# A change to a kernel

A Trainium2 kernel in Tile for eight cores. Each change is traced through the code before it is run; then its result is given, and at the end why.

## The inputs

From the reference program:

~~~python
D_MODEL = 1024
BATCH = 1
SEQ = 512
DEPTH = 2
SSM_WIDTH = D_MODEL // 2
SSM_GROUP = 16
SSM_GROUPS = SSM_WIDTH // SSM_GROUP
SSM_STATE = 64
SSM_DT_MIN = 1e-3
SSM_DT_MAX = 1e-1
RET_HEADS = 4
RET_QK_DIM = D_MODEL // 16
RET_V_DIM = 2 * RET_QK_DIM
RET_QK_WIDTH = RET_HEADS * RET_QK_DIM
RET_V_WIDTH = RET_HEADS * RET_V_DIM
RET_CHUNK = 128
RET_THETA = 10000.0
ATT_HEADS = 8
ATT_HEAD_DIM = 64
ATT_WIDTH = ATT_HEADS * ATT_HEAD_DIM
MOBA_BLOCK = 256
MOBA_TOPK = 3
ATT_Q_CHUNK = 128
ROPE_THETA = 500000.0
ROPE_DIM = ATT_HEAD_DIM // 4
N_BRANCH = 3
FFN_HIDDEN = 2816
CONV_WIDTH = 3
NORM_EPS = 1e-6
NEG_INF = -1e30
IN_SPLITS = [SSM_WIDTH, RET_QK_WIDTH, RET_QK_WIDTH, RET_V_WIDTH, RET_V_WIDTH,
             ATT_WIDTH, ATT_WIDTH, ATT_WIDTH, N_BRANCH * D_MODEL]
N_IN = sum(IN_SPLITS)
kernel_name = "hybrid_s5_retention_moba_convffn"
~~~

The reference program's inputs, by name, type and shape, before any split over the cores:

~~~text
x: bfloat16 [1, 512, 1024]
norm1_g: bfloat16 [2, 1024]
w_in: bfloat16 [2, 1024, 6656]
ssm_lambda_re: bfloat16 [2, 32, 64]
ssm_lambda_im: bfloat16 [2, 32, 64]
ssm_log_dt: bfloat16 [2, 32]
ssm_b_re: bfloat16 [2, 32, 64, 16]
ssm_b_im: bfloat16 [2, 32, 64, 16]
ssm_c_re: bfloat16 [2, 32, 16, 64]
ssm_c_im: bfloat16 [2, 32, 16, 64]
ssm_d: bfloat16 [2, 512]
ssm_w_glu: bfloat16 [2, 512, 512]
ret_gn_g: bfloat16 [2, 512]
attn_qn_g: bfloat16 [2, 64]
attn_kn_g: bfloat16 [2, 64]
w_br_ssm: bfloat16 [2, 512, 1024]
w_br_ret: bfloat16 [2, 512, 1024]
w_br_att: bfloat16 [2, 512, 1024]
w_o: bfloat16 [2, 1024, 1024]
norm2_g: bfloat16 [2, 1024]
ffn_w_up: bfloat16 [2, 1024, 5632]
ffn_conv_w: bfloat16 [2, 3, 5632]
ffn_conv_b: bfloat16 [2, 5632]
ffn_w_down: bfloat16 [2, 2816, 1024]
~~~

## The kernel

This version passes the check below. Parts that the changes do not touch are left out, as marked.

~~~python
import contextlib
import math
import numpy as np
import ml_dtypes
import concourse.bass as bass
import concourse.tile as tile
from concourse import mybir
F32 = mybir.dt.float32
F16 = mybir.dt.float16
BF16 = mybir.dt.bfloat16
ALU = mybir.AluOpType
ACTF = mybir.ActivationFunctionType
AXX = mybir.AxisListType.X
D = 1024
L = 512
NL = 2
EPS = 1e-6
NCHUNK = 2
T = L // NCHUNK
TH = T // 2
NT = T // 128
CS = 8
NH = TH // CS
NN = T // CS
FT = [(0, 128), (128, 128), (256, 96)]
MAGIC = 1.5 * 2.0 ** 23
TAGS = {"E": "B", "O": "C", "F": "D", "G": "A"}
STAG = {"junk": "q1", "r1": "q1", "r2": "q2", "BSP": "fng", "fnr2": "fnr", "fkr2": "fkr"}
TWO = {"p", "pts", "pr", "dgp", "mx", "sm", "vm", "rsq", "fth", "fgb", "fa1"}
# ... lines 30 to 98 left out
def kernel(tc, ins, outs):
    nc = tc.nc
    pid = nc.partition_id()
    Kernel(tc, nc, ins, outs, pid).run()
def weave(*gens):
    gens = list(gens)
    while gens:
        for g in list(gens):
            try:
                next(g)
            except StopIteration:
                gens.remove(g)
class Kernel:
    def __init__(self, tc, nc, ins, outs, pid):
        self.tc, self.nc, self.ins, self.outs, self.pid = tc, nc, ins, outs, pid
# ... lines 114 to 126 left out
    def mm(self, ch, shape=(128, 512), dt=F32):
        return self.pmm.tile(list(shape), dt, name=f"mm{ch}", tag=f"mm{ch}")
    def sc(self, shape=(128, 512), dt=F32):
        return self.psc.tile(list(shape), dt, name="sc", tag="sc")
    def st(self, ch, shape=(128, 512), dt=F32):
        return self.pst.tile(list(shape), dt, name=f"st{ch}", tag=f"st{ch}")
    def tmp(self, tag, shape, dt=F32):
        return self.tp.tile(list(shape), dt, name=tag, tag=tag, bufs=1 if tag in ("rb0", "rb1") else (2 if tag in TWO else NCHUNK))
    def stmp(self, tag, shape, dt=F32):
        return self.sup.tile(list(shape), dt, name=tag, tag=STAG.get(tag, tag))
    def act(self, out, in_, func, **kw):
        return self.nc.scalar.activation(out, in_, func, **kw)
    def stt(self, out, in0, scalar, in1, op0, op1):
        return self.nc.vector.scalar_tensor_tensor(out, in0, scalar, in1, op0, op1)
    def tt(self, out, a, b, op, eng=None):
        return (eng or self.nc.vector).tensor_tensor(out, a, b, op)
    def ts(self, out, a, s1, s2, op0, op1=None, eng=None):
        if op1 is None:
            return (eng or self.nc.vector).tensor_scalar(out, a, s1, None, op0)
        return (eng or self.nc.vector).tensor_scalar(out, a, s1, s2, op0, op1)
    def body(self):
        nc, cp = self.nc, self.cp
        f16, b16, f32, decay = _tables()
        df16 = nc.inline_tensor(f16, name="cf16")
        self.df16 = df16
        db16 = nc.inline_tensor(b16, name="cb16")
        df32 = nc.inline_tensor(f32, name="cf32")
        ddec = nc.inline_tensor(decay, name="cdec")
        n16 = f16.shape[1]
        self.x0tok = []
        for ch in range(NCHUNK):
            self.x0tok.append(self.ap.tile([128, NT, D], BF16, name=f"x0tok{ch}", tag=f"evB{ch}"))
        self.cb = cp.tile([128, 256], BF16, name="cb")
        nc.scalar.dma_start(out=self.cb[:], in_=db16[:, :])
        self.c16 = cp.tile([128, n16], F16, name="c16")
        nc.scalar.dma_start(out=self.c16[:, 1024:n16], in_=df16[:, 1024:n16])
        self.load_x0(0)
        self.c32 = cp.tile([128, f32.shape[1]], F32, name="c32")
        self.x0own = cp.tile([128, 4, 128], BF16, name="x0own")
        self.decay = cp.tile([128, L], F32, name="decay")
        c = self.c16
        self.COS, self.SIN = c[:, 0:512], c[:, 512:1024]
        self.PERM, self.ID16 = c[:, 1024:1152], c[:, 1152:1280]
        self.SWAP, self.NSWAP, self.ID2 = c[:, 1280:1408], c[:, 1408:1536], c[:, 1536:1664]
        self.IDB, self.MASK = self.cb[:, 0:128], self.cb[:, 128:256]
        self.ID32 = self.c32[:, 0:128]
        m = self.c32[:, 128:224]
        self.KIDX, self.NIDX, self.GM = m[:, 0:9], m[:, 9:25], m[:, 73:77]
        self.SGN, self.GQK = m[:, 77:78], m[:, 78:80]
        self.IDD = self.c32[:, 224:288]
        self.ones = cp.tile([128, 1], BF16, name="ones")
        nc.vector.memset(self.ones[:], 1.0)
        self.nhalf = cp.tile([128, 8], F32, name="nhalf")
        nc.vector.memset(self.nhalf[:], -0.5)
        wp = self.wp
        self.GP = wp.tile([128, 9, 320], F16, name="GP")
        self.BSP = wp.tile([128, 576], F16, name="BSP")
        self.KB = wp.tile([128, 8, 128], F16, name="KB")
        self.GLU = wp.tile([128, 8, 128], BF16, name="glu")
        self.W = [dict() for _ in range(NL)]
        self.S = {}
        self.load_small()
        nc.scalar.dma_start(out=self.c32[:], in_=df32[:, :])
        self.load_proj(0, lambda: self.load_x0(1))
        nc.sync.dma_start(out=self.decay[:], in_=ddec[bass.ds(self.pid, 1)].rearrange("o p f -> (o p) f"))
        nc.sync.dma_start(
            out=self.x0own[:],
            in_=self.ins["x"][0].rearrange("(a p) d -> p a d", p=128)[:, :, bass.ds(self.pid * 128, 128)],
        )
        self.load_glu(0)
        self.load_mid(0)
        self.load_ffn(0)
        self.prep_vec()
        self.prep_x0(0)
        self.norm0(0)
        self.prep_x0(1)
        self.norm0(1)
        self.prep_vec2()
        self.prep_tab()
        self.prep_small(0)
        weave(self.proj_qkv(0, 0))
        self.prep_ssm(0)
        self.retgate(0, 0)
        weave(self.attention(0, 0), self.gates(0, 0), self.ssm(0, 0))
        weave(self.retention(0, 0), self.proj_qkv(0, 1))
        self.prep_res()
        self.glu(0, 0)
        self.retgate(0, 1)
        weave(self.ssm(0, 1), self.attention(0, 1))
        self.merge(0, 0)
        self.load_proj(1)
        weave(self.retention(0, 1), self.gates(0, 1))
        self.wo(0, 0)
        self.glu(0, 1)
        self.prep_conv(0)
        self.merge(0, 1)
        self.load_glu(1)
        self.load_mid(1)
        self.load_ffn(1)
        self.norm(0, 0, "D")
        self.wo(0, 1)
        self.ffn(0, 0)
        self.norm(0, 1, "D")
        self.prep_ssm(1)
        self.prep_small(1)
        self.reduce(0, 0)
        self.norm(1, 0, "F")
        self.ffn(0, 1)
        self.reduce(0, 1)
        self.phase1(1, 0)
        self.norm(1, 1, "F")
        self.glu(1, 0)
        weave(self.ssm(1, 1), self.proj_qkv(1, 1))
        self.merge(1, 0)
        self.retgate(1, 1)
        self.wo(1, 0)
        weave(self.attention(1, 1), self.gates(1, 1))
        weave(self.retention(1, 1))
        self.norm(1, 0, "D")
        self.prep_conv(1)
        self.glu(1, 1)
        self.merge(1, 1)
        self.wo(1, 1)
        self.ffn(1, 0)
        self.norm(1, 1, "D")
        self.reduce(1, 0)
        self.ffn(1, 1)
        self.reduce(1, 1)
    def phase1(self, l, ch):
        weave(self.ssm(l, ch), self.proj_qkv(l, ch))
        self.retgate(l, ch)
        weave(self.attention(l, ch), self.gates(l, ch))
        weave(self.retention(l, ch))
    def mid(self, l, ch):
        self.glu(l, ch)
        self.merge(l, ch)
        self.wo(l, ch)
    def load_x0(self, ch):
        for a in range(NT):
            r = (ch * NT + a) * 128
            eng = self.nc.scalar if a == 1 and ch == 0 else self.nc.sync
            eng.dma_start(out=self.x0tok[ch][:, a, :], in_=self.ins["x"][0][r : r + 128, :])
    def load_proj(self, l, after=None):
        nc, pid = self.nc, self.pid
        w = self.W[l]
        src = self.ins["w_in"][l].rearrange("(k p) c -> p k c", p=128)
        def seg(name, width, parts, eng=nc.sync):
            t = self.wp.tile([128, 8, width], BF16, name=f"{name}{l}", tag=name)
            for o, off, n in parts:
                eng.dma_start(out=t[:, :, o : o + n], in_=src[:, :, bass.ds(off, n)])
            w[name] = t
        hp = pid * 64
        hh = (pid // 2) * 64
        other = (pid // 2) * 256 + 64 - pid * 64
        seg("wq", 128, [(0, hp + 2048, 64), (64, hh + 512, 64)])
        seg("wk", 128, [(0, hp + 2560, 64), (64, hh + 768, 64)])
        seg("wv", 192, [(0, hp + 3072, 64), (64, hp + 1024, 64), (128, other + 1024, 64)])
        if after is not None:
            after()
            nc.sync.dma_start(out=self.c16[:, 0:1024], in_=self.df16[:, 0:1024])
        seg("wu", 64, [(0, hp, 64)])
        seg("wgr", 64, [(0, hp + 1536, 64)])
        seg("wgt", 384, [(b * 128, pid * 128 + 3584 + b * 1024, 128) for b in range(3)])
    def load_small(self):
        nc, pid, ins = self.nc, self.pid, self.ins
        wp = self.wp
        g, e = nc.gpsimd, nc.scalar
        pg = wp.tile([12, 128], BF16, name="pg")
        g.dma_start(out=pg[0:8, :], in_=ins["norm1_g"][0].rearrange("(k p) -> k p", p=128))
        pl = wp.tile([24, 128], BF16, name="pl")
        for i, nm in enumerate(("ssm_lambda_re", "ssm_lambda_im")):
            e.dma_start(out=pl[i * 8 : i * 8 + 8, 0:64], in_=ins[nm].rearrange("l g p -> (l g) p"))
        ldt = wp.tile([128, 2, 4], BF16, name="ldt")
        g.dma_start(out=ldt[:], in_=ins["ssm_log_dt"][:, :].partition_broadcast(128))
        for i, nm in enumerate(("ssm_d", "ret_gn_g", "attn_qn_g", "attn_kn_g")):
            g.dma_start(out=pl[16 + 2 * i : 18 + 2 * i, 0:64], in_=ins[nm][:, :])
        ba1 = wp.tile([128, 8, 16], BF16, name="ba1")
        ba2 = wp.tile([128, 8, 16], BF16, name="ba2")
        bre = ins["ssm_b_re"].rearrange("l g p h -> p (l g) h")
        bim = ins["ssm_b_im"].rearrange("l g p h -> p (l g) h")
        g.dma_start(out=ba1[0:64], in_=bre)
        g.dma_start(out=ba1[64:128], in_=bim)
        g.dma_start(out=ba2[0:64], in_=bim)
        g.dma_start(out=ba2[64:128], in_=bre)
        cn = wp.tile([64, 2, 2, 64], BF16, name="cn")
        g.dma_start(out=cn[:, :, 0, :], in_=ins["ssm_c_re"].rearrange("l g h p -> (g h) l p"))
        g.dma_start(out=cn[:, :, 1, :], in_=ins["ssm_c_im"].rearrange("l g h p -> (g h) l p"))
        g.dma_start(out=pg[8:10, :], in_=ins["norm2_g"][:, bass.ds(pid * 128, 128)])
        g.dma_start(out=pg[10:12, :], in_=ins["norm1_g"][:, bass.ds(pid * 128, 128)])
        g.memset(self.GP[:], 0.0)
        g.memset(self.BSP[:], 0.0)
        g.memset(self.KB[:], 0.0)
        g.memset(self.GLU[:], 0.0)
        cw = wp.tile([4, 2, 2, 352], BF16, name="cw")
        for h in range(2):
            sl = bass.ds(pid * 352 + h * 2816, 352)
            g.dma_start(out=cw[0:3, :, h, :], in_=ins["ffn_conv_w"].rearrange("l j c -> j l c")[:, :, sl])
            g.dma_start(out=cw[3:4, :, h, :], in_=ins["ffn_conv_b"][:, :].unsqueeze(0)[:, :, sl])
        self.P = dict(pg=pg, pl=pl, ldt=ldt, cn=cn, ba1=ba1, ba2=ba2, cw=cw)
    def load_glu(self, l):
        nc, ins, glu = self.nc, self.ins, self.GLU
        gsrc = ins["ssm_w_glu"][l].rearrange("(r p) c -> p r c", p=64)
        nc.sync.dma_start(out=glu[0:64, :, 0:64], in_=gsrc)
        nc.sync.dma_start(out=glu[64:128, :, 64:128], in_=gsrc)
    def load_mid(self, l):
        nc, pid, ins, wp = self.nc, self.pid, self.ins, self.wp
        w = self.W[l]
        wra = wp.tile([128, 8, 128], BF16, name=f"wra{l}", tag="wra")
        nc.sync.dma_start(out=wra[0:64], in_=ins["w_br_ret"][l].rearrange("(r p) c -> p r c", p=64))
        nc.sync.dma_start(out=wra[64:128], in_=ins["w_br_att"][l].rearrange("(r p) c -> p r c", p=64))
        ws = wp.tile([128, 8, 128], BF16, name=f"ws{l}", tag="ws")
        ssrc = ins["w_br_ssm"][l].rearrange("(r p) c -> p r c", p=64)
        nc.sync.dma_start(out=ws[0:64], in_=ssrc)
        nc.sync.dma_start(out=ws[64:128], in_=ssrc)
        wo = wp.tile([128, 8, 128], BF16, name=f"wo{l}", tag="wo")
        nc.sync.dma_start(out=wo[:], in_=ins["w_o"][l].rearrange("(r p) c -> p r c", p=128))
        w.update(glu=self.GLU, wra=wra, ws=ws, wo=wo)
    def load_ffn(self, l):
        nc, pid, ins, wp = self.nc, self.pid, self.ins, self.wp
        w = self.W[l]
        src = ins["ffn_w_up"][l].rearrange("(k p) c -> p k c", p=128)
        up = wp.tile([128, 8, 704], BF16, name=f"up{l}", tag="up")
        for h in range(2):
            for k in range(0, 8, 4):
                nc.sync.dma_start(
                    out=up[:, k : k + 4, h * 352 : h * 352 + 352],
                    in_=src[:, k : k + 4, bass.ds(pid * 352 + h * 2816, 352)],
                )
        dn = wp.tile([128, 3, 1024], BF16, name=f"dn{l}", tag="dn")
        for i, (o, n) in enumerate(FT):
            nc.sync.dma_start(out=dn[0:n, i, :], in_=ins["ffn_w_down"][l][o : o + n, :])
        w.update(up=up, dn=dn)
    def prep_vec(self):
        nc, wp = self.nc, self.wp
        ps = self.st(0, (128, 12), BF16)
        nc.tensor.transpose(ps[:, 0:8], self.P["pg"][0:8], self.IDB[0:8, 0:8])
        pg = wp.tile([128, 8], F32, name="pgc")
        nc.vector.tensor_copy(pg[:], ps[:, 0:8])
        self.pg = pg
    def prep_vec2(self):
        nc, wp, P = self.nc, self.wp, self.P
        pl = P["pl"]
        nc.vector.tensor_copy(pl[:, 64:128], pl[:, 0:64])
        ps = self.st(1, (128, 40), BF16)
        nc.tensor.transpose(ps[:, 0:24], pl[:], self.IDB[0:24, 0:24])
        nc.tensor.transpose(ps[:, 24:36], P["pg"][:], self.IDB[0:12, 0:12])
        pc = wp.tile([128, 36], F32, name="pc")
        nc.vector.tensor_copy(pc[:], ps[:, 0:36])
        self.pc = pc
        for l in range(NL):
            w = self.W[l]
            w["g2"] = pc[:, 32 + l : 33 + l]
            w["g1n"] = pc[:, 35:36]
            w["dcol"], w["gn"] = pc[:, 16 + l : 17 + l], pc[:, 18 + l : 19 + l]
    def prep_small(self, l):
        nc, wp = self.nc, self.wp
        w, pc = self.W[l], self.pc
        gq = wp.tile([128, 2], F32, name=f"gq{l}")
        nc.vector.tensor_copy(gq[:], self.GQK)
        self.tt(gq[0:64, 0:1], pc[0:64, 20 + l : 21 + l], self.GQK[0:64, 0:1], ALU.mult)
        self.tt(gq[0:64, 1:2], pc[0:64, 22 + l : 23 + l], self.GQK[0:64, 1:2], ALU.mult)
        for src, tn in ((self.COS, "rtc"), (self.SIN, "rts")):
            t = wp.tile([128, 2, L], F16, name=f"{tn}{l}", tag=tn)
            for i in range(2):
                self.ts(t[:, i, :], src, gq[:, i : i + 1], None, ALU.mult)
            w[tn] = t
    def prep_conv(self, l):
        nc, wp = self.nc, self.wp
        w = self.W[l]
        pcw = self.st(1, (128, 6, 4), BF16)
        cwc = wp.tile([128, 6, 4], F32, name=f"cwc{l}")
        for h in range(2):
            for i, (o, n) in enumerate(FT):
                nc.tensor.transpose(pcw[0:n, i * 2 + h, :], self.P["cw"][:, l, h, o : o + n], self.IDB[0:4, 0:4])
        nc.vector.tensor_copy(cwc[:, 0:4, :], pcw[:, 0:4, :])
        nc.vector.tensor_copy(cwc[0:96, 4:6, :], pcw[0:96, 4:6, :])
        w["cwc"] = cwc
        hb = wp.tile([128, 3], F32, name=f"hb{l}")
        for i, (o, n) in enumerate(FT):
            self.ts(hb[0:n, i : i + 1], cwc[0:n, 2 * i, 3:4], 0.5, None, ALU.mult)
        w["hb"] = hb
        dg = wp.tile([128, 6, 3, 128], F16, name=f"dg{l}", tag="dg")
        for i, (o, n) in enumerate(FT):
            for h in range(2):
                for j in range(3):
                    self.ts(dg[0:n, i * 2 + h, j, 0:n], self.ID16[0:n, 0:n], cwc[0:n, i * 2 + h, j : j + 1], None, ALU.mult)
        w["dg"] = dg
    def prep_x0(self, ch):
        nc = self.nc
        if ch == 0:
            self.ss0 = self.cp.tile([128, 4], F32, name="ss0")
            self.x0T = []
            self.xres = []
        junk = self.stmp("junk", (128, D), BF16)
        xt = self.x0tok[ch]
        for a in range(NT):
            self.act(junk[:], xt[:, a, :], ACTF.Square, accum_out=self.ss0[:, ch * NT + a : ch * NT + a + 1])
        o = self.ap.tile([128, 8, T], F16, name=f"x0T{ch}", tag=f"evD{ch}")
        for k in range(0, 8, 2):
            ps = self.mm(ch, (128, 2, NT, 128), BF16)
            for q in range(2):
                for a in range(NT):
                    nc.tensor.transpose(ps[:, q, a, :], xt[:, a, (k + q) * 128 : (k + q + 1) * 128], self.IDB)
            for q in range(2):
                g = self.pg[:, k + q : k + q + 1]
                src = ps[:, q].rearrange("p a t -> p (a t)")
                if ch:
                    self.act(o[:, k + q, :], src, ACTF.Copy, scale=g)
                else:
                    self.ts(o[:, k + q, :], src, g, None, ALU.mult)
        self.x0T.append(o)
    def prep_res(self):
        nc = self.nc
        for ch in range(NCHUNK):
            ps = self.mm(ch, (128, NT, 128), BF16)
            for a in range(NT):
                nc.tensor.transpose(ps[:, a, :], self.x0own[:, ch * NT + a, :], self.IDB)
            t = self.ap.tile([128, T], F32, name=f"xres0_{ch}", tag=f"xF{ch}")
            self.act(t[:], ps[:].rearrange("p a t -> p (a t)"), ACTF.Copy)
            self.xres.append(t)
    def frac_sincos(self, turns, shape, s_out, c_out, pre, eng):
        r = self.stmp(pre + "r", shape)
        self.ts(r[:], turns, MAGIC, MAGIC, ALU.add, ALU.subtract, eng=eng)
        f = self.stmp(pre + "f", shape)
        self.tt(f[:], turns, r[:], ALU.subtract, eng=eng)
        g = self.stmp(pre + "g", shape)
        self.ts(g[:], f[:], 0.25, None, ALU.add, eng=eng)
        r2 = self.stmp(pre + "r2", shape)
        self.ts(r2[:], g[:], MAGIC, MAGIC, ALU.add, ALU.subtract, eng=eng)
        self.tt(g[:], g[:], r2[:], ALU.subtract, eng=eng)
        tp = 2.0 * math.pi * (1.0 - 1e-7)
        self.act(s_out, f[:], ACTF.Sin, scale=tp)
        self.act(c_out, g[:], ACTF.Sin, scale=tp)
    def prep_tab(self):
        nc, wp, P = self.nc, self.wp, self.P
        tt, ts, stmp = self.tt, self.ts, self.stmp
        pool = nc.gpsimd
        lam = self.pc
        lre, lim = lam[:, 0:8], lam[:, 8:16]
        dt = stmp("dt", (128, 8))
        self.act(dt[:], P["ldt"][:].rearrange("p l g -> p (l g)"), ACTF.Exp)
        ar = stmp("ar", (128, 8))
        tt(ar[:], lre, dt[:], ALU.mult)
        th = stmp("th", (128, 8))
        self.stt(th[:], lim, 1.0 / (2.0 * math.pi), dt[:], ALU.mult, ALU.mult)
        rr = stmp("thr", (128, 8))
        ts(rr[:], th[:], MAGIC, MAGIC, ALU.add, ALU.subtract)
        tt(th[:], th[:], rr[:], ALU.subtract)
        th8 = stmp("th8", (128, 8))
        ts(th8[:], th[:], 8.0, None, ALU.mult)
        rr8 = stmp("thr8", (128, 8))
        ts(rr8[:], th8[:], MAGIC, MAGIC, ALU.add, ALU.subtract)
        tt(th8[:], th8[:], rr8[:], ALU.subtract)
        bk = [128, 9, 8]
        kx = self.KIDX.unsqueeze(2).to_broadcast(bk)
        mag = stmp("mag", bk)
        tt(mag[:], ar[:].unsqueeze(1).to_broadcast(bk), kx, ALU.mult)
        self.act(mag[:], mag[:], ACTF.Exp)
        b25 = [128, 25, 8]
        ang = stmp("ang", b25)
        tt(ang[:, 0:9], th[:].unsqueeze(1).to_broadcast(bk), kx, ALU.mult)
        b16 = [128, 16, 8]
        tt(ang[:, 9:25], th8[:].unsqueeze(1).to_broadcast(b16), self.NIDX.unsqueeze(2).to_broadcast(b16), ALU.mult)
        sk, ck = stmp("sk", b25), stmp("ck", b25)
        self.frac_sincos(ang[:], b25, sk[:], ck[:], "fk", nc.vector)
        bn = [128, 8, 64]
        ts(sk[:, 9:25], sk[:, 9:25], self.SGN, None, ALU.mult, eng=pool)
        COSN = wp.tile(bn, F32, name="COSN")
        SINN = wp.tile(bn, F32, name="SINN")
        bo = [128, 8, 8, 8]
        def lo(t):
            return t[:, 9:17].rearrange("p n g -> p g n").unsqueeze(2).to_broadcast(bo)
        def hi(t):
            return t[:, 17:25].rearrange("p n g -> p g n").unsqueeze(3).to_broadcast(bo)
        def v4(t):
            return t[:].rearrange("p g (a b) -> p g a b", b=8)
        p1 = stmp("fnf", bn)
        tt(v4(p1), lo(ck), hi(ck), ALU.mult, eng=pool)
        p2 = stmp("fng", bn)
        tt(v4(p2), lo(sk), hi(sk), ALU.mult, eng=pool)
        tt(COSN[:], p1[:], p2[:], ALU.subtract, eng=pool)
        p3 = stmp("fnf", bn)
        tt(v4(p3), lo(ck), hi(sk), ALU.mult, eng=pool)
        p4 = stmp("fng", bn)
        tt(v4(p4), lo(sk), hi(ck), ALU.mult, eng=pool)
        tt(SINN[:], p3[:], p4[:], ALU.add, eng=pool)
        RHO = wp.tile(bn, F32, name="RHO")
        rho = wp.tile([128, 8], F32, name="rho")
        nc.vector.tensor_copy(rho[:], mag[:, 8, :])
        pool.tensor_copy(RHO[:], rho[:].unsqueeze(2).to_broadcast(bn))
        for ch in range(NCHUNK):
            pool.memset(RHO[:, :, ch * NN], 0.0)
        lr, li = wp.tile(bk, F32, name="lr"), wp.tile(bk, F32, name="li")
# ... lines 520 to 526 left out
        nr = stmp("nr", (128, 8))
        ts(nr[:], lr[:, 1, :], 1.0, None, ALU.subtract)
        wr, wi = wp.tile([128, 8], F32, name="wr"), wp.tile([128, 8], F32, name="wi")
        a, b = stmp("wa", (128, 8)), stmp("wb", (128, 8))
# ... lines 531 to 538 left out
        tt(wi[:], a2[:], den[:], ALU.mult)
        ts(P["ba2"][0:64], P["ba2"][0:64], -1.0, None, ALU.mult)
        cn4 = wp.tile([64, 2, 2, 2, 64], BF16, name="cn4")
        cn = P["cn"]
        nc.vector.tensor_copy(cn4[:, :, 0, 0, :], cn[:, :, 0, :])
        ts(cn4[:, :, 0, 1, :], cn[:, :, 1, :], -1.0, None, ALU.mult)
        ts(cn4[:, :, 1, 0, :], cn[:, :, 1, :], -1.0, None, ALU.mult)
        ts(cn4[:, :, 1, 1, :], cn[:, :, 0, :], -1.0, None, ALU.mult)
        for l in range(NL):
            g = slice(4 * l, 4 * l + 4)
            self.W[l].update(
                COSN=COSN[:, g, :], SINN=SINN[:, g, :], RHO=RHO[:, g, :], rho=rho[:, g],
# ... lines 551 to 553 left out
    def prep_ssm(self, l):
        nc, wp = self.nc, self.wp
        w = self.W[l]
        tt, ts, stmp = self.tt, self.ts, self.stmp
        pool = nc.gpsimd
        lr, li = w["lr"], w["li"]
        GP, BSP, KB = self.GP, self.BSP, self.KB
        bs = [128, 4, 16]
        wrb, wib = w["wr"].unsqueeze(2).to_broadcast(bs), w["wi"].unsqueeze(2).to_broadcast(bs)
        BS, BS2 = stmp("BS", bs), stmp("BS2", bs)
        t1, t2 = stmp("bt1", bs), stmp("bt2", bs)
        tt(t1[:], w["ba1"], wrb, ALU.mult)
        tt(t2[:], w["ba2"], wib, ALU.mult)
        tt(BS[:], t1[:], t2[:], ALU.add)
        t3, t4 = stmp("bt3", bs), stmp("bt4", bs)
        tt(t3[:], w["ba2"], wrb, ALU.mult)
        tt(t4[:], w["ba1"], wib, ALU.mult)
        tt(BS2[:], t3[:], t4[:], ALU.subtract)
        b4 = [128, 8, 4, 16]
        q1, q2 = stmp("q1", b4), stmp("q2", b4)
        tt(q1[:], BS[:].unsqueeze(1).to_broadcast(b4), lr[:, 0:8, :].unsqueeze(3).to_broadcast(b4), ALU.mult)
        tt(q2[:], BS2[:].unsqueeze(1).to_broadcast(b4), li[:, 0:8, :].unsqueeze(3).to_broadcast(b4), ALU.mult)
        WS = stmp("WS", (128, 8, 2, 64), F16)
        f1, f2 = q1[:].rearrange("p k g h -> p k (g h)"), q2[:].rearrange("p k g h -> p k (g h)")
        tt(WS[:, :, 0, :], f1, f2, ALU.add)
        self.act(WS[:, :, 1, :], WS[:, :, 0, :], ACTF.Copy)
        psw = self.st(1, (128, 8, 128), F16)
        for k in range(8):
            nc.tensor.transpose(psw[:, k, :], WS[:, k].rearrange("p d c -> p (d c)"), self.ID16)
        wsf = stmp("wsf", (128, 8, 128), F16)
        self.act(wsf[:], psw[:], ACTF.Copy)
        WT = wp.tile([128, 4, 8, 128], F16, name=f"WT{l}", tag="WT")
        for g in range(4):
            ts(WT[:, g], wsf[:], self.GM[:, g : g + 1], None, ALU.mult)
        w["WT"] = WT
        psn = self.st(1, (128, 128), BF16)
        for i in range(2):
            nc.tensor.transpose(psn[:, i * 64 : i * 64 + 64], w["cn4"][:, i].rearrange("q a p -> q (a p)"), self.IDB[0:64, 0:64])
        ca = stmp("ca", (128, 2, 4, 16))
        nc.vector.tensor_copy(ca[:].rearrange("p a g h -> p (a g h)"), psn[:])
        c4 = [128, 9, 4, 16]
        r1, r2 = stmp("r1", c4), stmp("r2", c4)
        tt(r1[:], ca[:, 0].unsqueeze(1).to_broadcast(c4), lr.unsqueeze(3).to_broadcast(c4), ALU.mult)
        tt(r2[:], ca[:, 1].unsqueeze(1).to_broadcast(c4), li.unsqueeze(3).to_broadcast(c4), ALU.mult)
        tt(GP[:].rearrange("p k (g c) -> p k g c", c=80)[:, :, :, 0:16], r1[:], r2[:], ALU.add)
        bv = BSP[:].rearrange("p (g c) -> p g c", c=144)
        for d in range(2):
            nc.vector.tensor_copy(bv[:, :, d * 64 : d * 64 + 16], BS[:])
        psk = self.st(1, (128, 8, 64))
        for g in range(4):
            nc.tensor.matmul(
                psk[:], BSP[:, g * 128 : g * 128 + 128], GP[:, 0:8, g * 64 : g * 64 + 64], start=(g == 0), stop=(g == 3)
            )
        k0 = stmp("k0", (128, 64))
        self.stt(k0[:], self.IDD, w["dcol"], psk[:, 0, :], ALU.mult, ALU.add)
        for h in range(2):
            r = slice(h * 64, h * 64 + 64)
            nc.vector.tensor_copy(KB[r, 0, r], k0[r, :])
            self.act(KB[r, 1:8, r], psk[r, 1:8, :], ACTF.Copy)
        w.update(GP=GP, KB=KB)
    def rsqrt(self, out, ssq, scale, n):
# ... lines 615 to 618 left out
        m, y, a = m[:, 0:n], y[:, 0:n], a[:, 0:n]
        self.ts(m, ssq, scale, EPS, ALU.mult, ALU.add)
        self.ts(a.bitcast(I32), m.bitcast(I32), 1, None, ALU.logical_shift_right)
        self.ts(y.bitcast(I32), a.bitcast(I32), -1.0, float(0x5F3759DF), ALU.mult, ALU.add)
        for it in range(2):
            self.stt(a, y, -0.5, y, ALU.mult, ALU.mult)
            self.tt(a, a, m, ALU.mult)
            self.stt(out if it == 1 else y, a, 1.5, y, ALU.add, ALU.mult)
    def bcast_rows(self, ps, col, rows, n=NT):
        for i in range(n):
            self.nc.tensor.matmul(
                ps[0:rows, i * 128 : i * 128 + 128],
                col[:, i : i + 1].to_broadcast([128, rows]),
                self.ID16,
                start=True,
                stop=True,
            )
    def norm_apply(self, ch, rcol, src):
        nc = self.nc
        ps = self.st(ch, (128, T))
        self.bcast_rows(ps, rcol, 128)
        rb = self.tmp(f"rb{ch}", (128, T), F16)
        self.act(rb[:], ps[:], ACTF.Copy)
        xn = self.ap.tile([128, 8, T], F16, name=f"xn{ch}", tag=f"xn{ch}")
        for k in range(0, 8, 2):
            self.tt(xn[:, k : k + 2, :], src(k), rb[:].unsqueeze(1).to_broadcast([128, 2, T]), ALU.mult)
        self.xn = getattr(self, "xn", {})
        self.xn[ch] = xn
    def norm0(self, ch):
        rc = self.tmp(f"rc{ch}", (128, NT), F16)
        self.rsqrt(rc[:], self.ss0[:, ch * NT : (ch + 1) * NT], 1.0 / D, NT)
        self.norm_apply(ch, rc, lambda k: self.x0T[ch][:, k : k + 2, :])
    def norm(self, l, ch, which):
        al = self.S[which, ch]
        st = self.tmp(f"nst{ch}", (128, NT))
        self.nc.vector.tensor_reduce(
            st[:], al[:, :, T : T + 2 * NT].bitcast(F32).rearrange("p r t -> p t r"), AXX, ALU.add
        )
        rc = self.tmp(f"rc{ch}", (128, NT), F16)
        self.rsqrt(rc[:], st[:], 1.0 / D, NT)
        self.norm_apply(ch, rc, lambda k: al[:, k : k + 2, 0:T])
    def exchange(self, key, ch, msg, shape, pattern, dt=F16, mode="repeat", raw=False):
        tc = self.tc
        after = getattr(self, "last", None)
        every = self.ap.tile(shape, dt, name=f"ev{key}{ch}", tag=f"ev{TAGS.get(key, key)}{ch}")
        with tc.collective(replica_groups=ALL8, shared_outs=[every[:]], sems=1, stream=f"s{ch}") as cc:
            (recv,) = cc.sems
            dst, src = every[:], msg
            if raw:
                dst, src = dst.bitcast(mybir.dt.uint16), src.bitcast(mybir.dt.uint16)
            with tc.issue_after(after) if after else contextlib.nullcontext():
                inc = cc.remote_dma_broadcast_einops(dst, src, remote_sem=recv, **{mode: pattern})
            self.last = [
                i for i in self.nc.cur_bb.bb.instructions
                if isinstance(i, mybir.InstRemoteDMABroadcastHostgenTriggerAnt)
            ][-1]
            cc.wait_inc(recv, inc, acquire=[every[:]])
        self.S[key, ch] = every
        return every
    def proj_u(self, l, ch):
        nc, w, xn = self.nc, self.W[l], self.xn[ch]
        ps = self.st(ch, (128, TH))
        for h in range(2):
            for k in range(8):
                nc.tensor.matmul(
                    ps[h * 64 : h * 64 + 64, :], w["wu"][:, k, :], xn[:, k, h * TH : (h + 1) * TH],
                    start=(k == 0), stop=(k == 7),
                )
        u = self.ap.tile([128, TH], F16, name=f"u{ch}", tag=f"u{ch}")
        self.act(u[:], ps[:], ACTF.Copy)
        self.S["u", ch] = u
    def ssm(self, l, ch):
        nc, w = self.nc, self.W[l]
        self.proj_u(l, ch)
        yield
        u = self.S["u", ch]
        nsl = slice(ch * NN, (ch + 1) * NN)
# ... lines 696 to 703 left out
        for h in range(2):
# ... lines 705 to 707 left out
            self.tt(sb[:, :, o], bp[h][:], w["SINN"][:, :, n], ALU.mult)
        yield
        zp = self.st(ch, (128, 4, NN))
        nc.tensor.matmul(zp[:], self.ID16, cb[:], start=True, stop=False)
        nc.tensor.matmul(zp[:], self.SWAP, sb[:], start=False, stop=True)
        z = self.ap.tile([128, 4, NN], F32, name=f"z{ch}", tag=f"z{ch}")
# ... lines 714 to 735 left out
        self.tt(sz[:], z[:], w["SINN"][:, :, nsl], ALU.mult)
        yield
        sp = self.st(ch, (128, 4, NN))
        nc.tensor.matmul(sp[:], self.ID16, cz[:], start=True, stop=False)
        nc.tensor.matmul(sp[:], self.NSWAP, sz[:], start=False, stop=True)
        Sp = self.ap.tile([128, 4, NN + 1], F16, name=f"Sp{ch}", tag=f"Sp{ch}")
# ... lines 742 to 746 left out
        self.S["Sp", ch] = Sp
        yield
        y = self.st(ch, (128, NH, 8))
        uv = u[:].rearrange("p (n j) -> p n j", j=8)
# ... lines 751 to 767 left out
        inner = self.tmp("inner", (128, TH))
        self.ts(inner[:], x2[:], 2.0 * c1 * 0.044715, 2.0 * c1, ALU.mult, ALU.add)
        self.tt(inner[:], inner[:], xh[:], ALU.mult)
        th = self.tmp("x2", (128, TH))
        self.act(th[:], inner[:], ACTF.Tanh)
        yg = self.ap.tile([128, TH], F16, name=f"yg{ch}", tag=f"yg{ch}")
        self.stt(yg[:], th[:], 1.0, xh[:], ALU.add, ALU.mult)
        self.S["yg", ch] = yg
        self.exchange("A", ch, yg[:], [128, 8, TH], "R p f -> S p R f")
    def proj_qkv(self, l, ch):
        nc, w, xn = self.nc, self.W[l], self.xn[ch]
        S = self.S
        ps = self.mm(ch, (128, 2, T))
        for i, nm in enumerate(("q", "k")):
            for k in range(8):
                nc.tensor.matmul(ps[:, i, :], w["w" + nm][:, k, :], xn[:, k, :], start=(k == 0), stop=(k == 7))
        sq = self.tmp("sqqk", (64, 2, T), BF16)
        self.act(sq[:], ps[0:64], ACTF.Square)
        raw = self.tmp("rawqk", (128, 2, T), F16)
        self.act(raw[:], ps[:], ACTF.Copy)
        yield
        ssq = self.st(ch, (128, 2, NT))
        for i in range(2):
            for a in range(NT):
                nc.tensor.matmul(ssq[:, i, a : a + 1], sq[:, i, a * 128 : a * 128 + 128], self.ones[0:64, :], start=True, stop=True)
        rq = self.tmp("rq", (128, 2, NT), F16)
        self.rsqrt(rq[:].rearrange("p a t -> p (a t)"), ssq[:].rearrange("p a t -> p (a t)"), 1.0 / 64, 2 * NT)
        tsl = slice(ch * T, (ch + 1) * T)
        cc = self.tmp("rcqk", (128, 2, T), F16)
        ss = self.tmp("rsqk", (128, 2, T), F16)
        self.tt(cc[:], raw[:], w["rtc"][:, :, tsl], ALU.mult)
        self.tt(ss[:], raw[:], w["rts"][:, :, tsl], ALU.mult)
        v = self.ap.tile([128, NT, 192], F16, name=f"v{ch}", tag=f"v{ch}")
        ps = self.mm(ch, (128, NT, 192))
        for a in range(NT):
            for k in range(8):
                nc.tensor.matmul(ps[:, a, :], xn[:, k, a * 128 : a * 128 + 128], w["wv"][:, k, :], start=(k == 0), stop=(k == 7))
        nm = self.tmp("vm", (128, NT))
        nc.vector.tensor_reduce(nm[:], ps[:, :, 64:192], AXX, ALU.add, negate=True)
        self.ts(nm[:], nm[:], 1.0 / 128, None, ALU.mult)
        self.act(v[:, :, 0:64], ps[:, :, 0:64], ACTF.Copy)
        self.tt(v[:, :, 64:192], ps[:, :, 64:192], nm[:].unsqueeze(2).to_broadcast([128, NT, 128]), ALU.add)
        S["v", ch] = v
        yield
        po = self.mm(ch, (128, 2, T))
        nc.tensor.matmul(po[:], self.ID16, cc[:], start=True, stop=False)
        nc.tensor.matmul(po[:], self.PERM, ss[:], start=False, stop=True)
        pb = self.st(ch, (64, 2 * T))
        self.bcast_rows(pb, rq[:].rearrange("p a t -> p (a t)"), 64, 2 * NT)
        rb = self.tmp("rbq", (64, 2, T), F16)
        self.act(rb[:].rearrange("p a t -> p (a t)"), pb[:], ACTF.Copy)
        o = self.ap.tile([128, 2, T], F16, name=f"qk{ch}", tag=f"qk{ch}")
        self.tt(o[0:64], po[0:64], rb[:], ALU.mult)
        self.act(o[64:128], po[64:128], ACTF.Copy)
        S["qT", ch], S["kT", ch] = o[:, 0, :], o[:, 1, :]
        S["b1", ch] = self.ap.tile([128, T], F16, name=f"b1{ch}", tag=f"b1{ch}")
    def attention(self, l, ch):
        nc, S = self.nc, self.S
        yp = self.mm(ch, (128, T))
        for i in range(NT):
            gi = ch * NT + i
            nk = gi + 1
            sp = self.sc((128, nk, 128))
            for c2 in range(ch + 1):
                n = NT if c2 < ch else i + 1
                last = c2 == ch
                nc.tensor.matmul(
                    sp[:, c2 * NT : c2 * NT + n, :].rearrange("p a t -> p (a t)"),
                    S["qT", ch][0:64, i * 128 : i * 128 + 128],
                    S["kT", c2][0:64, 0 : n * 128],
                    start=(c2 == 0), stop=False, skip_group_check=True,
                )
            nc.tensor.matmul(sp[:, gi, :], self.IDB, self.MASK, start=False, stop=True, skip_group_check=True)
            spf = sp[:].rearrange("p a t -> p (a t)")
            yield
            mx = self.tmp("mx", (128, 1))
            nc.vector.tensor_reduce(mx[:], spf, AXX, ALU.max, negate=True)
            p = self.tmp("p", (128, 4, 128), F16)
            sm = self.tmp("sm", (128, 1))
            self.act(p[:, 0:nk, :].rearrange("p a t -> p (a t)"), spf, ACTF.Exp, bias=mx[:], accum_out=sm[:])
            nc.vector.reciprocal(sm[:], sm[:])
            dg = self.tmp("dgp", (128, 128), F16)
            self.ts(dg[:], self.ID2, sm[:], None, ALU.mult)
            yield
            pt = self.sc((128, 4, 128))
            for m in range(nk):
                nc.tensor.matmul(pt[:, m, :], p[:, m, :], dg[:], start=True, stop=True)
            pts = self.tmp("pts", (128, 4, 128), F16)
            if i % 2:
                self.act(pts[:, 0:nk, :], pt[:, 0:nk, :], ACTF.Copy)
            else:
                nc.vector.tensor_copy(pts[:, 0:nk, :], pt[:, 0:nk, :])
            for m in range(nk):
                nc.tensor.matmul(
                    yp[64:128, i * 128 : i * 128 + 128], S["v", m // NT][:, m % NT, 0:64], pts[:, m, :],
                    start=(m == 0), stop=(m == nk - 1),
                )
        self.act(S["b1", ch][64:128, :], yp[64:128, :], ACTF.Copy)
    def retgate(self, l, ch):
        nc, w, xn = self.nc, self.W[l], self.xn[ch]
        ps = self.mm(ch, (64, T))
        for k in range(8):
            nc.tensor.matmul(ps[:], w["wgr"][:, k, :], xn[:, k, :], start=(k == 0), stop=(k == 7))
        th = self.tmp("grt", (64, T), F16)
        self.act(th[:], ps[:], ACTF.Tanh, scale=0.5)
        gs = self.tmp("gs", (64, T), F16)
        self.stt(gs[:], th[:], 1.0, ps[:], ALU.add, ALU.mult)
        self.S["gs", ch] = gs
    def retention(self, l, ch):
        nc, S, w = self.nc, self.S, self.W[l]
        gs = S["gs", ch]
        op = self.mm(ch, (128, T))
        nkt = (ch + 1) * NT
        for m in range(nkt):
            off = max(0, m - ch * NT) * 128
            n = T - off
            sp = self.sc((128, n))
            nc.tensor.matmul(
                sp[:], S["kT", m // NT][64:128, (m % NT) * 128 : (m % NT) * 128 + 128], S["qT", ch][64:128, off:T],
                start=True, stop=True,
            )
            yield
            d0 = ch * T + off - m * 128
            pr = self.tmp("pr", (128, T), F16)
            self.tt(pr[:, 0:n], sp[:], self.decay[:, d0 : d0 + n], ALU.mult)
            nc.tensor.matmul(
                op[:, off:T], S["v", m // NT][:, m % NT, 64:192], pr[:, 0:n],
                start=(m == 0), stop=(m == nkt - 1), skip_group_check=True,
            )
        yield
        sq = self.tmp("osq", (128, T), BF16)
        self.act(sq[:], op[:], ACTF.Square)
        ssq = self.st(ch, (128, NT))
        for a in range(NT):
            nc.tensor.matmul(ssq[:, a : a + 1], sq[:, a * 128 : a * 128 + 128], self.ones[:], start=True, stop=True)
        t1 = self.tmp("ret1", (64, T))
        self.stt(t1[:], op[0:64, :], w["gn"][0:64, :], gs[:], ALU.mult, ALU.mult)
        rc = self.tmp("orc", (128, NT), F16)
        self.rsqrt(rc[:], ssq[:], 1.0 / 128, NT)
        pb = self.st(ch, (64, T))
        self.bcast_rows(pb, rc, 64)
        self.tt(S["b1", ch][0:64, :], pb[:], t1[:], ALU.mult)
        self.exchange("B", ch, S["b1", ch][:], [128, 8, T], "R p f -> S p R f")
    def gates(self, l, ch):
        nc, w, xn = self.nc, self.W[l], self.xn[ch]
        tg = self.ap.tile([128, 3, T], F16, name=f"tg{ch}", tag=f"tg{ch}")
        for b0, n in ((1, 2), (0, 1)):
            ps = self.mm(ch, (128, n, T))
            for b in range(n):
                for k in range(8):
                    c = (b0 + b) * 128
                    nc.tensor.matmul(ps[:, b, :], w["wgt"][:, k, c : c + 128], xn[:, k, :], start=(k == 0), stop=(k == 7))
                yield
            self.act(tg[:, b0 : b0 + n, :], ps[:], ACTF.Tanh, scale=0.5)
        self.S["tg", ch] = tg
    def glu(self, l, ch):
        nc, w, S = self.nc, self.W[l], self.S
        ps = self.st(ch, (128, TH))
        for r in range(8):
            nc.tensor.matmul(ps[:], w["glu"][:, r, :], S["A", ch][:, r, :], start=(r == 0), stop=(r == 7))
        th = self.tmp("glt", (128, TH), F16)
        self.act(th[:], ps[:], ACTF.Tanh, scale=0.5)
        ys = self.ap.tile([128, TH], F16, name=f"ys{ch}", tag=f"ys{ch}")
        self.stt(ys[:], th[:], 1.0, S["yg", ch][:], ALU.add, ALU.mult)
        self.exchange("G", ch, ys[:], [128, 8, TH], "R p f -> S p R f")
    def merge(self, l, ch):
        nc, w, S = self.nc, self.W[l], self.S
        tg = S["tg", ch]
        ms = []
        zr, za = self.mm(ch, (128, T)), self.mm(ch, (128, T))
        for r in range(8):
            nc.tensor.matmul(zr[:], w["wra"][0:64, r, :], S["B", ch][0:64, r, :], start=(r == 0), stop=(r == 7))
            nc.tensor.matmul(za[:], w["wra"][64:128, r, :], S["B", ch][64:128, r, :], start=(r == 0), stop=(r == 7))
        for b, z in ((1, zr), (2, za)):
            m = self.tmp(f"mg{b}", (128, T), F16)
            self.stt(m[:], tg[:, b, :], 1.0, z[:], ALU.add, ALU.mult)
            ms.append(m)
        s1 = self.tmp("mgs", (128, T), F16)
        self.tt(s1[:], ms[0][:], ms[1][:], ALU.add)
        zs = [self.mm(ch, (128, TH)), self.mm(ch, (128, TH))]
        for r in range(8):
            for h in range(2):
                p = slice(h * 64, h * 64 + 64)
                nc.tensor.matmul(zs[h][:], w["ws"][p, r, :], S["G", ch][p, r, :], start=(r == 0), stop=(r == 7))
        m0 = self.tmp("mg0", (128, T), F16)
        for h in range(2):
            o = slice(h * TH, (h + 1) * TH)
            self.stt(m0[:, o], tg[:, 0, o], 1.0, zs[h][:], ALU.add, ALU.mult)
        mo = self.ap.tile([128, T], F16, name=f"mo{ch}", tag=f"mo{ch}")
        self.tt(mo[:], s1[:], m0[:], ALU.add)
        self.exchange("C", ch, mo[:], [128, 8, T], "R p f -> S p R f")
    def residual_out(self, ch, ps, scale, g, key):
        nc = self.nc
        xr = self.xres[ch]
        xo = self.ap.tile([128, T], F32, name=f"x{key}{ch}", tag=f"x{key}{ch}")
        self.stt(xo[:], ps, scale, xr[:], ALU.mult, ALU.add)
        self.xres[ch] = xo
        if g is None:
            return
        msg = self.ap.tile([128, T + 2 * NT], F16, name=f"m{key}{ch}", tag=f"m{key}{ch}")
        sq = self.tmp("xsq", (128, T), BF16)
        self.act(sq[:], xo[:], ACTF.Square)
        self.ts(msg[:, 0:T], xo[:], g, None, ALU.mult)
        ssq = self.st(ch, (128, NT))
        for a in range(NT):
            nc.tensor.matmul(ssq[:, a : a + 1], sq[:, a * 128 : a * 128 + 128], self.ones[:], start=True, stop=True)
        nc.vector.tensor_copy(msg[:, T : T + 2 * NT].bitcast(F32), ssq[:])
        self.exchange(key, ch, msg[:], [128, 8, T + 2 * NT], "R p f -> S p R f", raw=True)
    def wo(self, l, ch):
        nc, w, S = self.nc, self.W[l], self.S
        ps = self.mm(ch, (128, T))
        for r in range(8):
            nc.tensor.matmul(ps[:], w["wo"][:, r, :], S["C", ch][:, r, :], start=(r == 0), stop=(r == 7))
        self.residual_out(ch, ps[:], 0.25, w["g2"], "D")
    def ffn(self, l, ch):
        nc, w, S, xn = self.nc, self.W[l], self.S, self.xn[ch]
        hr = self.ap.tile([128, 6, T + 2], F16, name=f"hr{ch}", tag=f"hr{ch}")
        if ch == 0:
            nc.gpsimd.memset(hr[:, :, 0:2], 0.0)
        else:
            pv = S["hr", ch - 1]
            nc.vector.tensor_copy(hr[:, 0:4, 0:2], pv[:, 0:4, T : T + 2])
            nc.vector.tensor_copy(hr[0:96, 4:6, 0:2], pv[0:96, 4:6, T : T + 2])
        S["hr", ch] = hr
        a = self.ap.tile([128, 3, T], F16, name=f"fa{ch}", tag=f"fa{ch}")
        for i, (o, n) in enumerate(FT):
            ps = self.mm(ch, (128, 2, T))
            for h in range(2):
                for k in range(8):
                    nc.tensor.matmul(
                        ps[0:n, h, :], w["up"][:, k, h * 352 + o : h * 352 + o + n], xn[:, k, :],
                        start=(k == 0), stop=(k == 7),
                    )
            nc.vector.tensor_copy(hr[0:n, 2 * i, 2 : T + 2], ps[0:n, 0, :])
            self.act(hr[0:n, 2 * i + 1, 2 : T + 2], ps[0:n, 1, :], ACTF.Copy)
            cp = self.st(ch, (128, 2, T))
            for h in range(2):
                for t in range(3):
                    nc.tensor.matmul(
                        cp[0:n, h, :], w["dg"][0:n, 2 * i + h, t, 0:n], hr[0:n, 2 * i + h, t : t + T],
                        start=(t == 0), stop=(t == 2),
                    )
            th = self.tmp("fth", (128, T), F16)
            self.act(th[0:n, :], cp[0:n, 0, :], ACTF.Tanh, scale=0.5, bias=w["hb"][0:n, i : i + 1])
            gb = self.tmp("fgb", (128, T), F16)
            self.act(gb[0:n, :], cp[0:n, 0, :], ACTF.Identity, scale=0.5, bias=w["hb"][0:n, i : i + 1])
            a1 = self.tmp("fa1", (128, T), F16)
            self.stt(a1[0:n, :], th[0:n, :], 1.0, gb[0:n, :], ALU.add, ALU.mult)
            self.stt(a[0:n, i, :], cp[0:n, 1, :], w["cwc"][0:n, 2 * i + 1, 3:4], a1[0:n, :], ALU.add, ALU.mult)
        me = self.ap.tile([128, 8, T], F16, name=f"me{ch}", tag=f"xn{ch}")
        for c in range(0, 8, 2):
            ps = self.mm(ch, (128, 2, T))
            for q in range(2):
                for i, (o, n) in enumerate(FT):
                    nc.tensor.matmul(
                        ps[:, q, :], w["dn"][0:n, i, (c + q) * 128 : (c + q) * 128 + 128], a[0:n, i, :],
                        start=(i == 0), stop=(i == 2),
                    )
            if (c // 2) % 2:
                nc.vector.tensor_copy(me[:, c : c + 2, :], ps[:])
            else:
                self.act(me[:, c : c + 2, :], ps[:], ACTF.Copy)
        self.exchange("E", ch, me[:], [128, 8, T], "R p S f -> S p R f", mode="rearrange")
    def reduce(self, l, ch):
        nc, w, S = self.nc, self.W[l], self.S
        ps = self.mm(ch, (128, T))
        for r in range(8):
            nc.tensor.matmul(ps[:], self.ID16, S["E", ch][:, r, :], start=(r == 0), stop=(r == 7))
        self.residual_out(ch, ps[:], 1.0, w["g1n"] if l + 1 < NL else None, "F")
        if l + 1 == NL:
            self.finish(ch)
    def finish(self, ch):
        nc = self.nc
        ps = self.mm(ch, (128, NT, 128))
        for a in range(NT):
            nc.tensor.transpose(ps[:, a, :], self.xres[ch][:, a * 128 : a * 128 + 128], self.ID32)
        om = self.ap.tile([128, NT, 128], BF16, name=f"om{ch}")
        nc.vector.tensor_copy(om[:], ps[:])
        oa = self.exchange("O", ch, om[:], [128, NT, 1024], "R p a c -> S p a (R c)", dt=BF16)
        dst = self.outs[0][0].rearrange("(q p) d -> p q d", p=128)[:, ch * NT : (ch + 1) * NT, :]
        nc.sync.dma_start(out=dst, in_=oa[:])
~~~

## The check

Each version is built for the chip and then run in the instruction-level simulator with its race detector on. The run must end, and the outputs must be finite and agree with the reference within bounds. A version can fail by a data race, a semaphore race, a deadlock, NaN or inf, wrong values, a read of memory that it has not written, or a refusal by the build. The simulator fills memory that was never written with NaN and refuses most reads of bytes that still belong to an earlier tile. Tile gives a tile its slot at its first write; tiles of one tag take their slots in the order in which the code first writes them, while other ready work may be reordered; a deadlock over slots is found when the kernel is built. The race detector takes semaphore waits and drains, with what follows from them, as order. Queue order serves between TensorE's matmuls and transposes, except in the row-tile case below; on another engine it does not order a compute instruction's write after an earlier compute instruction's read, whatever the distance. It also counts as data races, when nothing orders them, two engines on one PSUM bank and 32-partition quadrant, reads included; two matmuls from different row tiles of one tiling mode into one bank and quadrant; and two Pool instructions in which different Q7 cores both read or both write the same 16 partitions, the cores being counted from each operand's start partition. A wait on an engine's compute instruction covers its earlier compute instructions. Most reads of SBUF or PSUM bytes last written under another tensor's name are refused, padding included.

## Change 1, to the kernel above

~~~diff
--- before.py
+++ after.py
@@ -207,15 +207,15 @@
         weave(self.proj_qkv(0, 0))
         self.prep_ssm(0)
         self.retgate(0, 0)
-        weave(self.attention(0, 0), self.gates(0, 0), self.ssm(0, 0))
-        weave(self.retention(0, 0), self.proj_qkv(0, 1))
+        weave(self.attret(0, 0), self.ssm(0, 0), self.proj_qkv(0, 1))
+        weave(self.gates(0, 0))
         self.prep_res()
         self.glu(0, 0)
         self.retgate(0, 1)
-        weave(self.ssm(0, 1), self.attention(0, 1))
+        weave(self.ssm(0, 1), self.attret(0, 1))
         self.merge(0, 0)
         self.load_proj(1)
-        weave(self.retention(0, 1), self.gates(0, 1))
+        weave(self.gates(0, 1))
         self.wo(0, 0)
         self.glu(0, 1)
         self.prep_conv(0)
@@ -225,10 +225,10 @@
         self.load_ffn(1)
         self.norm(0, 0, "D")
         self.wo(0, 1)
+        self.prep_small(1)
+        self.prep_ssm(1)
         self.ffn(0, 0)
         self.norm(0, 1, "D")
-        self.prep_ssm(1)
-        self.prep_small(1)
         self.reduce(0, 0)
         self.norm(1, 0, "F")
         self.ffn(0, 1)
@@ -240,8 +240,8 @@
         self.merge(1, 0)
         self.retgate(1, 1)
         self.wo(1, 0)
-        weave(self.attention(1, 1), self.gates(1, 1))
-        weave(self.retention(1, 1))
+        weave(self.attret(1, 1))
+        weave(self.gates(1, 1))
         self.norm(1, 0, "D")
         self.prep_conv(1)
         self.glu(1, 1)
@@ -255,8 +255,8 @@
     def phase1(self, l, ch):
         weave(self.ssm(l, ch), self.proj_qkv(l, ch))
         self.retgate(l, ch)
-        weave(self.attention(l, ch), self.gates(l, ch))
-        weave(self.retention(l, ch))
+        weave(self.attret(l, ch))
+        weave(self.gates(l, ch))
     def mid(self, l, ch):
         self.glu(l, ch)
         self.merge(l, ch)
@@ -409,7 +409,7 @@
         for i, (o, n) in enumerate(FT):
             for h in range(2):
                 for j in range(3):
-                    self.ts(dg[0:n, i * 2 + h, j, 0:n], self.ID16[0:n, 0:n], cwc[0:n, i * 2 + h, j : j + 1], None, ALU.mult)
+                    self.ts(dg[0:n, i * 2 + h, j, 0:n], self.ID16[0:n, 0:n], cwc[0:n, i * 2 + h, j : j + 1], None, ALU.mult, eng=nc.gpsimd)
         w["dg"] = dg
     def prep_x0(self, ch):
         nc = self.nc
@@ -873,6 +873,13 @@
         gs = self.tmp("gs", (64, T), F16)
         self.stt(gs[:], th[:], 1.0, ps[:], ALU.add, ALU.mult)
         self.S["gs", ch] = gs
+    def attret(self, l, ch):
+        gens = [self.attention(l, ch), self.retention(l, ch)]
+        done = object()
+        while gens:
+            gens = [g for g in gens if next(g, done) is not done]
+            yield
+        self.exchange("B", ch, self.S["b1", ch][:], [128, 8, T], "R p f -> S p R f")
     def retention(self, l, ch):
         nc, S, w = self.nc, self.S, self.W[l]
         gs = S["gs", ch]
@@ -907,7 +914,6 @@
         pb = self.st(ch, (64, T))
         self.bcast_rows(pb, rc, 64)
         self.tt(S["b1", ch][0:64, :], pb[:], t1[:], ALU.mult)
-        self.exchange("B", ch, S["b1", ch][:], [128, 8, T], "R p f -> S p R f")
     def gates(self, l, ch):
         nc, w, xn = self.nc, self.W[l], self.xn[ch]
         tg = self.ap.tile([128, 3, T], F16, name=f"tg{ch}", tag=f"tg{ch}")
~~~

### Trace

1. The hunks in order.
 - Body, layer 0: `attret(0, 0)`, `ssm(0, 0)` and `proj_qkv(0, 1)` share a weave; `gates(0, 0)` follows alone. Tags mm0, mm1, sc, st0, st1.
 - `weave(self.ssm(0, 1), self.attret(0, 1))`, with `gates(0, 1)` alone after `load_proj(1)`. Tags mm1, sc, st1, tg1.
 - `prep_small(1)` and `prep_ssm(1)` move before `ffn(0, 0)`, and swap. Buffers rtc, rts, GP, BSP, KB, WT, st1.
 - Layer 1, chunk 1, and `phase1`: `attret`, then gates.
 - `prep_conv`: the dg products go to `nc.gpsimd`.
 - New `attret`; exchange "B" leaves `retention` for it. Buffers b1 and evB.

2. The loop of `attret`, by hand. For chunk 0, attention has NT = 2 turns of two yields, so its fifth call ends it. Retention has nkt = 2, two yields in the loop and one after, so its fourth call ends it. `gens = [g for g in gens if next(g, done) is not done]` drops retention on call four and attention on call five. It then yields once with an empty list, and the sixth call reaches the exchange. For chunk 1, attention ends on call five and retention (nkt = 4, five yields) on six; the exchange is on call seven. A plain `yield` returns None, which is not `done`, so nothing is dropped early.

3. Is b1 whole when sent? `self.act(S["b1", ch][64:128, :], yp[64:128, :], ACTF.Copy)` fills the upper half at attention's end; `self.tt(S["b1", ch][0:64, :], pb[:], t1[:], ALU.mult)` fills the lower at retention's end. Both precede the exchange line in every weave. The tile was made by the same chunk's `proj_qkv`, completed before each attret: `weave(self.proj_qkv(0, 0))` for chunk 0, the first weave for chunk 1, and the ssm/proj weaves in layer 1. Moving the exchange is needed, because retention of chunk 0 ends before attention; it was moved.

4. Do the two accumulators exhaust mm? `yp` and `op` are now both live in mm{ch}. The pool's buffer counts are left out. `merge` holds `zr, za = self.mm(ch, (128, T)), self.mm(ch, (128, T))` with interleaved first writes and last writes, both read afterwards; m for zr needs the r = 7 product of zr, which does not depend on za. That alone would not prove two slots if work can be reordered. If there were a single slot, op would be written first (round 2), and its release needs only `sq` and `t1`, which need sp, v, gn and gs, nothing from yp. Then yp would follow. So neither count gives a cycle.

5. Does the other mm0 use in that weave close a cycle? proj_qkv(0, 1) uses mm1 and st1. The `bp` tiles of ssm come from left-out lines, so their tag is not known. Their visible use, `self.tt(sb[:, :, o], bp[h][:], w["SINN"][:, :, n], ALU.mult)`, has no operand from attention or retention. op's release has none from ssm either. A queue op, bp, yp would drain from the front.

6. The sc tag, order of first writes by attention and retention: attention sp for i = 0, retention sp for m = 0, retention sp for m = 1 (round 2), attention pt for i = 0 and sp for i = 1 (round 3). Attention's sp is freed by the max and Exp; retention's by the pr product; pt by the pts copy. Could pts block? It has two slots, freed by the yp matmuls, which need the yp slot; step 4 gives that once op can finish. Does op finishing need a sc slot behind a blocked pt? For chunk 0 the retention sp for m = 1 precedes pt, so no. For chunk 1 on one mm slot it could: op would need later sc tiles for m = 2 and 3. So is one mm1 slot possible? pts has two slots, so pt 0 and pt 1 are released before any yp matmul: turn i = 0 and i = 1 each write one pts. NT is 2, so pts never runs out and sc drains regardless. The tags p, mx, sm and dgp have two slots for two turns as well. pr has two slots, each freed by op's matmul, and op is first in line after earlier mm1 tiles. No cycle.

7. st tags: retention's `ssq` and `pb` now interleave with ssm's zp, sp, y in st0. Neither chain reads the other's result, and every tile's inputs come from tiles ahead of it in its own chain. The queue drains.

8. PSUM row tiles. Attention scores contract `S["qT", ch][0:64, ...]`, retention scores `[64:128, ...]`: different row tiles. Can they meet in one bank? Each sc tile owns its bank while live, and the next owner writes after the release by the former's Vector or Scalar reader, which itself waited on the matmul. yp and op are separate tiles too. The Trainium skill's PSUM page says that colliding requires the same bank and quadrant, so concurrent row tiles in separate banks are clean. `start=True` in op clears bits only in op's bank, so yp's sums survive.

9. Temporaries. gs has two slots: gs(0,0) is read by retention(0,0) before gs(0,1) is even needed, and gs(1,0) comes after retention(0,0). rawqk, rcqk, osq, orc and ret1 have NCHUNK slots or two. The scratch of `rsqrt` is partly left out; its products end inside one call, with no yield.

10. Gates later. `gates(0, 0)` reads xn0, whose next write is `norm(0, 0, "D")`, further down; tg0 is read in `merge(0, 0)`, after it. `gates(0, 1)` reads W[0]'s wgt after `load_proj(1)` is issued; wgt1 is another tile of the tag, and its first write waits for the release of wgt0. Gates needs nothing from the layer-1 loads. For layer 1, tg1 precedes `merge(1, 1)`, and xn1 changes only at the later norm. Closed.

11. The moved preparation. rtc0's last read is in proj_qkv(0, 1), long before. GP, KB and WT are last read by ssm(0, 1), also earlier, and, outside `prep_ssm`, next read by ssm(1, 0), in `phase1`; BSP is read only in `prep_ssm`. `prep_ssm` does not read rtc, and `prep_small` reads only pc, GQK, COS, SIN, so the swap is free. The STAG pairs q1/r1 and q2/r2 keep their order. st1 is used in completed groups.

12. Exchange order. A(0) and B(0) may change places in the trace, since part of ssm is left out. Both are on stream s0, in the same order on all cores. `issue_after(after)` orders each trigger behind the previous one; neither message's data comes from the other. E takes it after merge. Closed.

13. dg on Pool. Operands: ID16 in SBUF fp16, `cwc` in SBUF fp32 as a [P, 1] scalar, output SBUF fp16; no PSUM, so the skill's bar on GpSimd touching PSUM is kept. The form matches the existing Pool scaling by SGN. Rows: cwc's third group is written only in 0:96, and n = 96 there. All operands start at partition 0, so core k handles 16k..16k+15 in every one of the 18 products and no two cores share partitions. Their output is read by ffn's matmuls under semaphores made by Tile; dg1 waits for ffn(0, 1)'s reads. Its inputs need no later exchange, so the Pool queue is not blocked in a cycle.

14. Weighing. No fault follows from the printed lines. The riskiest new access is the joint b1 tile sent by exchange B, closed by its placement after `while gens:` in `attret`; second is the pairing of yp and op in mm, closed by independent releases. The hidden ssm lines and pool sizes leave some doubt. The forecast is that the version passes.

Verdict before the run: it passes the check (chance of passing: 83 in 100).

### Result

The version passed the check.

## Why change 1 passed

A near version read memory that it had not written, or went out of bounds:

~~~text
concourse.bass_interp.WorkerFailure: Worker process crashed during simulation: 2 (exit code 1), 8 (exit code 1)
Worker 2 raised RuntimeError: Attempt to read data for sbuf tensor b10_512 (id: 105) accessed memory that's partially uninitialized
(The other workers' errors are in this exception's `raised`, and on stderr.)
~~~

From that version to this one:

~~~diff
--- before.py
+++ after.py
@@ -208,10 +208,10 @@
         self.prep_ssm(0)
         self.retgate(0, 0)
-        weave(self.attention(0, 0), self.retention(0, 0), self.ssm(0, 0), self.proj_qkv(0, 1))
+        weave(self.attret(0, 0), self.ssm(0, 0), self.proj_qkv(0, 1))
         weave(self.gates(0, 0))
         self.prep_res()
         self.glu(0, 0)
         self.retgate(0, 1)
-        weave(self.ssm(0, 1), self.attention(0, 1), self.retention(0, 1))
+        weave(self.ssm(0, 1), self.attret(0, 1))
         self.merge(0, 0)
         self.load_proj(1)
@@ -241,5 +241,5 @@
         self.retgate(1, 1)
         self.wo(1, 0)
-        weave(self.attention(1, 1), self.retention(1, 1))
+        weave(self.attret(1, 1))
         weave(self.gates(1, 1))
         self.norm(1, 0, "D")
@@ -256,5 +256,5 @@
         weave(self.ssm(l, ch), self.proj_qkv(l, ch))
         self.retgate(l, ch)
-        weave(self.attention(l, ch), self.retention(l, ch))
+        weave(self.attret(l, ch))
         weave(self.gates(l, ch))
     def mid(self, l, ch):
@@ -874,4 +874,11 @@
         self.stt(gs[:], th[:], 1.0, ps[:], ALU.add, ALU.mult)
         self.S["gs", ch] = gs
+    def attret(self, l, ch):
+        gens = [self.attention(l, ch), self.retention(l, ch)]
+        done = object()
+        while gens:
+            gens = [g for g in gens if next(g, done) is not done]
+            yield
+        self.exchange("B", ch, self.S["b1", ch][:], [128, 8, T], "R p f -> S p R f")
     def retention(self, l, ch):
         nc, S, w = self.nc, self.S, self.W[l]
@@ -908,5 +915,4 @@
         self.bcast_rows(pb, rc, 64)
         self.tt(S["b1", ch][0:64, :], pb[:], t1[:], ALU.mult)
-        self.exchange("B", ch, S["b1", ch][:], [128, 8, T], "R p f -> S p R f")
     def gates(self, l, ch):
         nc, w, xn = self.nc, self.W[l], self.xn[ch]
~~~

The easiest break is the send of b1. `attention` fills rows 64 to 127 in its last line, `self.act(S["b1", ch][64:128, :], yp[64:128, :], ACTF.Copy)`; `retention` fills rows 0 to 63 in its last `self.tt`. For chunk 0, NT = 2 gives attention four yields, so its fifth call ends it; retention yields three times and ends on its fourth.

In the near version `retention` itself sent b1, so the chunk 0 broadcast was traced before attention's copy existed. Dependencies follow traced accesses, so nothing could hold the send for a write issued later. The message names `b10_512`, chunk 0's b1, as "partially uninitialized": likely the upper half, read by the exchange. It prints neither the rows nor the instruction.

Here `attret` takes over the `exchange` and reaches it only after `while gens:` is empty, on its sixth call for chunk 0 and its seventh for chunk 1. Both writers are then already traced, and Tile orders the send behind them.

Chunk 1 hides the defect: retention has five yields there and ends on call six, after attention's fifth. The deciding rule is in the code, the generators' yield counts; the message confirms that the unwritten bytes are refused.

On a chip. No chip run of this version is shown, and a pass in the simulator leaves that open.

The trace in hindsight. The forecast was right. Steps 2 and 3 decided it: the call counts four and five for chunk 0, five and six for chunk 1, with the exchange on calls six and seven, all hold on recount, and "retention of chunk 0 ends before attention" is exactly what broke the near version. Steps 4 to 7 argued around pool sizes and `ssm` lines that are left out, step 9 around `rsqrt`, and step 11's claim that `ssm(0, 1)` last reads GP, KB and WT rests on left-out lines too. The pass settles the doubt about mm and sc slots for this build, and that dg on Pool raises no race in the simulator.

To carry over. When generators that fill parts of one tile are woven together, count each one's yields per chunk and check that the send is issued only after the last writer, since the order can differ between chunks.
